# A change to a kernel

A Trainium2 kernel in raw Bass. Each change is traced through the code before it is run; then its result is given, and at the end why.

## The inputs

From the reference program:

~~~python
D_MODEL = 1024
BATCH = 1
SEQ = 1024
DEPTH = 1
DEC_BATCH = 8
DEC_SEQ = 1
PAST_LEN = 8192
PAGE_SIZE = 128
HEAD_DIM = 64
DSA_GROUPS = ((128, 1), (512, 4), (2048, 16))
DSA_HG = 4
DSA_NG = len(DSA_GROUPS)
DSA_HEADS = DSA_HG * DSA_NG
DSA_OUT = DSA_HG * HEAD_DIM
MLA_HEADS = 8
MLA_NOPE = 64
MLA_ROPE = 32
MLA_V = 64
MLA_Q_LORA = 384
MLA_KV_LORA = 256
MLA_ROW = MLA_KV_LORA + MLA_ROPE
MLA_OUT = MLA_HEADS * MLA_V
MLA_SCALE = (MLA_NOPE + MLA_ROPE) ** -0.5
ROPE_THETA = 10000.0
MEM_TOKENS = 256
MEM_HEADS = 4
MEM_HEAD_DIM = 64
MEM_WIDTH = MEM_HEADS * MEM_HEAD_DIM
D_FF = 4 * D_MODEL
REL_BUCKETS = 32
REL_MAX_DIST = 2048
EPS = 1e-6
Q_BLOCK = 128
IN_SIZES = (DSA_HEADS * HEAD_DIM,) * 3 + (MLA_Q_LORA, MLA_KV_LORA, MLA_ROPE, D_MODEL, D_MODEL)
IN_WIDTH = sum(IN_SIZES)
kernel_name = 'hybrid_dilated_mla_memory_decoder_step'
~~~

The reference program's inputs, by name, type and shape:

~~~text
x_prompt: float32 [1, 1024, 1024]
x_sample: float32 [8, 1, 1024]
mem_prompt: float32 [1, 256, 1024]
cache_dsa_w128: float32 [1, 8, 128, 2, 4, 64]
cache_dsa_w512: float32 [1, 8, 512, 2, 4, 64]
cache_dsa_w2048: float32 [1, 8, 2048, 2, 4, 64]
cache_mla: float32 [1, 640, 128, 288]
cache_mem_kv: float32 [1, 8, 256, 2, 4, 64]
page_table: int32 [8, 64]
rel_bias: float32 [32, 12]
g_mix: float32 [1, 1024]
w_in: float32 [1, 1024, 5024]
g_q: float32 [1, 384]
w_uq: float32 [1, 384, 768]
g_kv: float32 [1, 256]
w_uk: float32 [1, 256, 8, 64]
w_uv: float32 [1, 256, 8, 64]
w_pa: float32 [1, 256, 1024]
w_pb: float32 [1, 512, 1024]
w_o: float32 [1, 1024, 1024]
g_cross: float32 [1, 1024]
g_mem: float32 [1, 1024]
w_cq: float32 [1, 1024, 256]
w_ckv: float32 [1, 1024, 512]
w_co: float32 [1, 256, 1024]
g_mlp: float32 [1, 1024]
w_up: float32 [1, 1024, 4096]
w_down: float32 [1, 4096, 1024]
g_final: float32 [1024]
~~~

## The kernel

This version passes the check below. Parts that the changes do not touch are left out, as marked.

~~~python
from contextlib import ExitStack
import numpy as np
import concourse.bass as bass
from concourse import mybir
F32 = mybir.dt.float32
F32R = mybir.dt.float32r
I32 = mybir.dt.int32
ALU = mybir.AluOpType
ACT = mybir.ActivationFunctionType
AX_X = mybir.AxisListType.X
AX_XY = mybir.AxisListType.XY
P = 128
D = 1024
KD = D // P
SEQ = 1024
NB = 8
T = SEQ + NB
NT = 3
TC = T // NT
QT = SEQ // P
# ... lines 21 to 24 left out
NG = 3
HG = 4
HD = 64
TAPS = 128
GW = HG * HD
DSA_W = NG * GW
VROW = 3 * P - 1
# ... lines 32 to 34 left out
H = 8
# ... lines 36 to 38 left out
MLA_SCALE = (NOPE + ROPE) ** -0.5
# ... lines 40 to 49 left out
CG = 3
# ... lines 51 to 55 left out
MT = MEM // P
# ... lines 57 to 61 left out
QKV_CH = OFF_CQ // P
LAT_CH = (QL + KL) // P
C_ID, C_SWAP, C_CAUSAL, C_HM, C_E = 0, P, 2 * P, 3 * P, 3 * P + 8
C_FLIP = C_E + 8
C_W = C_FLIP + P
def sub(a, *dims):
    return bass.AP(tensor=a.tensor, offset=a.offset, ap=[list(a.ap[0])] + [list(d) for d in dims])
# ... lines 69 to 84 left out
        self.eng, self.sem, self.n = eng, sem, 0
# ... lines 86 to 111 left out
def stage_dsa(nc, ins, outs, dsa, upper, top, sem, sb, ps, mats, ones, qkvT, oaT, obT, rel_scr, rec_scr, s_out,
# ... lines 113 to 115 left out
    ident = mats[:, C_ID:C_ID + P]
# ... lines 117 to 126 left out
    HB = NB // 2
# ... lines 128 to 136 left out
        def _(pe):
            for c in range(QKV_CH):
                last = nc.tensor.transpose(ps[0:NB, 2 + c // 4, (c % 4) * P:(c % 4 + 1) * P],
                                           qkvT[:, c, SEQ:T], ident)
            last.then_inc(s_turned, 1)
        @block.gpsimd
        def _(pool):
            nc.gpsimd.memset(q_two[:].bitcast(F32), 0.0).then_inc(s_parts, 1)
            nc.gpsimd.tensor_tensor(pick_b[:], mats[0:LO + NB, C_ID:C_ID + NB], mats[0:LO + NB, C_ID + LO:C_ID + LO + NB],
                                    ALU.add).then_inc(s_parts, 1)
        @block.vector
        def _(dve):
            dve.wait_ge(s_turned, 1)
            flat = ps[0:NB, 2:7, :].rearrange("p b n -> p (b n)")
            nc.vector.tensor_copy(skv[:].rearrange("p a n -> p (a n)"), flat[:, 0:3 * DSA_W]).then_inc(s_copied, 1)
            dve.wait_ge(s_parts, 2)
            nc.vector.tensor_copy(q_two[0:NB, :], flat[:, 0:DSA_W]).then_inc(s_parts, 1)
            dve.wait_ge(s_parts, 3)
            nc.vector.tensor_tensor(q_two[LO:LO + NB, :], flat[:, 0:DSA_W], q_two[0:NB, :].bitcast(F32), ALU.subtract)
        @block.sync
        def _(sp):
            for f in range(2):
                load_taps(sp, f, 0)
            sp.wait_ge(s_copied, 1)
            for g, (w, _d) in enumerate(GROUPS):
                for which in range(2):
                    sp.dma_start(outs[f"s_dsa_w{w}"][0, :, w - 1, which].rearrange("b h d -> b (h d)"),
                                 skv[:, 1 + which, g * GW:(g + 1) * GW]).then_inc(s_kept, 16)
    with ExitStack() as st:
        NK = 4
        ROWS = NB * HG
# ... lines 168 to 171 left out
        stat = sb(st, "s_stat", [ROWS, 4])
# ... lines 173 to 187 left out
            def _(sp):
                for b in range(NB):
                    a = rel_scr[0:1, P - 1:P]
                    src = bass.AP(tensor=a.tensor, offset=a.offset, ap=[[VROW, HG], [HG * VROW, NG], [1, TAPS + 1]])
                    sp.dma_start(sbias[b * HG:(b + 1) * HG], src).then_inc(bias_in, 16)
                for f in range(2):
                    sp.wait_ge(k_used, (f + 1) * HB)
                    load_taps(sp, f, 1)
                sp.wait_ge(s_kept, 16 * 2 * NG)
            @block.gpsimd
            def _(pool):
                nc.gpsimd.memset(pd[:], 0.0).then_inc(cleared, 1)
# ... lines 200 to 250 left out
            def _(act):
                act.wait_ge(maxed, 1)
                nc.scalar.activation(sfull[:].rearrange("p g n -> p (g n)"), sfull[:].rearrange("p g n -> p (g n)"),
                                     ACT.Exp, bias=stat[:, 1:2], accum_out=stat[:, 2:3]).then_inc(s_exp, 1)
# ... lines 255 to 318 left out
        return bass.AP(tensor=a.tensor, offset=a.offset, ap=[[1, P], [VROW, HG], [1, n]])
    with ExitStack() as st:
        kst = sb(st, "kst", [P, 2, GW])
        turned, copied, k_copied = sem("kv_turned"), sem("kv_copied"), sem("k_copied_out")
# ... lines 323 to 326 left out
        def rows_of(g, i, which):
            w, d = GROUPS[g]
            buf = outs[f"p_dsa_w{w}"][0, 0][:, which].rearrange("r h d -> r (h d)")
            if g == 0:
                return buf
            if g == 1:
                return buf.rearrange("(n r) f -> r n f", r=d)[i // 2]
            return buf.rearrange("(n r) f -> r n f", r=d // 2)[i]
# ... lines 335 to 359 left out
            def _(act):
                for u in range(NUN):
                    act.wait_ge(turned, u + 1)
                    nc.scalar.activation(vtok[:, u, :], ps[:, u % 2, 256:512], ACT.Copy).then_inc(copied, 1)
                for g in range(2):
                    act.wait_ge(flipped, 2 * g + 2)
                    nc.scalar.activation(tab01[:, g].rearrange("p h n -> p (h n)"),
                                         ps[:, 2 + 2 * g:4 + 2 * g, :].rearrange("p a n -> p (a n)"), ACT.Copy)
                act.wait_ge(flipped, 5)
                nc.scalar.activation(tab2[:].rearrange("p h n -> p (h n)"), ps[:, 6, :], ACT.Copy)
            @block.vector
            def _(dve):
                for n, u in enumerate(kunits):
                    dve.wait_ge(turned, u + 1)
                    if n >= 2:
                        dve.wait_ge(k_stored[n % 2], n // 2 * 16)
                    nc.vector.tensor_copy(kst[:, n % 2, :], ps[:, 6 + n % 2, 0:GW]).then_inc(k_copied, 1)
# ... lines 377 to 399 left out
        maxed, probs, turned = sem("dsa_maxed"), sem("dsa_probs"), sem("dsa_turned")
        pt_a, pt_v, summed, moved = sem("dsa_pt_a"), sem("dsa_pt_v"), sem("dsa_summed"), sem("dsa_moved")
        with nc.Block() as block:
            @block.sync
            def _(sp):
                for u, (g, i, q, _prev, d) in enumerate(units):
                    sp.wait_ge(probs, u + 1)
                    if g == 0:
                        dst = rec_scr[i * P:(i + 1) * P, g, :]
                    elif g == 1:
                        dst = rec_scr[:, g, :].rearrange("(n r) f -> r n f", r=d)[i // 2, (i % 2) * P:(i % 2 + 1) * P]
                    else:
                        dst = rec_scr[:, g, :].rearrange("(n r) f -> r n f", r=d // 2)[i]
                    sp.dma_start(dst, rec[:, u, :]).then_inc(rec_out, 16)
# ... lines 414 to 523 left out
def stage_mla(nc, ins, outs, top, sem, sb, ps, mats, ones, gq, gkv, latT, lat, obT, part_scr, s_copy, end_phase,
              s_out, n_out,
              ident_n, eps, oaT, rec_scr, merge, qkvT, dsa, upper, row_of, sub_row):
    ident = mats[:, C_ID:C_ID + P]
# ... lines 528 to 532 left out
    BH = NB * H
# ... lines 534 to 549 left out
    sq = take([P, 3, T])
# ... lines 551 to 569 left out
    squared, added, sums, rooted, inverted = (sem("lat_squared"), sem("lat_added"), sem("lat_sums"), sem("lat_rooted"),
                                              sem("lat_inverted"))
# ... lines 572 to 574 left out
    made, drained = sem("slot_made"), sem("slot_drained")
# ... lines 576 to 587 left out
    with nc.Block() as block, nc.allow_non_contiguous_dma(reason="weights as they lie"):
# ... lines 589 to 613 left out
            def token_sums(a, squares):
                for i, lo in enumerate(tiles9):
                    last = nc.tensor.matmul(ps[:, 7 - a, i:i + 1], squares[:, lo:lo + P], ones[:, 0:1],
                                            start=True, stop=True, skip_group_check=True)
                last.then_inc(sums, 1)
# ... lines 619 to 739 left out
        def _(pool):
            nc.gpsimd.memset(qs[:], 0.0).then_inc(qs_zeroed, 1)
            n = 0
            for r, (f, g) in enumerate(rounds):
                if g:
                    pool.wait_ge(scaled, r + 1)
                    if n:
                        pool.wait_ge(w_added, n)
                    o = oaT[:, :, f * HC:(f + 1) * HC]
                    nc.gpsimd.tensor_tensor(o, o, o_of[g][:, :, f * HC:(f + 1) * HC], ALU.add).then_inc(w_added, 1)
                    n += 1
# ... lines 751 to 841 left out
        stat = sb(st, "mla_stat", [P, 4, 4])
# ... lines 843 to 845 left out
        inverted = sem("mla_inverted")
        turned = [sem("mla_turned_lo"), sem("mla_turned_hi")]
# ... lines 848 to 856 left out
            def _(sp):
                for j in range(UNIT):
                    t = ins["page_table"][0:1, j * UPB:j * UPB + 1]
                    sp.dma_start(row_of[j * SUB:(j + 1) * SUB, :].rearrange("s (b v) -> s b v", b=NB),
                                 bass.AP(tensor=t.tensor, offset=t.offset, ap=[[0, SUB], [NPAGES, NB], [1, UPB]])
                                 ).then_inc(tab_in, 16)
                for g, (w, _d) in enumerate(GROUPS):
                    src, dst = ins[f"cache_dsa_w{w}"][0], outs[f"s_dsa_w{w}"][0]
                    for b in range(NB):
                        sp.dma_start(dst[b, 0:w - 1].rearrange("r k h d -> (r k h d)"),
                                     src[b, 1:w].rearrange("r k h d -> (r k h d)")).then_inc(s_copy, 16)
# ... lines 868 to 1056 left out
    with ExitStack() as st:
# ... lines 1058 to 1068 left out
        turned, used = ([sem(f"smla_{x}{k}") for k in range(CG)] for x in ("rt_turned", "rt_used"))
# ... lines 1070 to 1083 left out
        with nc.Block() as block:
# ... lines 1085 to 1101 left out
            def _(pool):
                for u in range(1, NU):
                    if u >= UPB:
                        pool.wait_ge(valued, u - (UPB - 1))
                    pool.indirect_dma_start(
                        rows[u % UPB][:].rearrange("p n f -> p (n f)"), None, cache_rows,
                        bass.IndirectOffsetOnAxis(ap=row_of[:, u:u + 1], axis=0)).then_inc(landed[u % UPB], 16)
            @block.tensor
            def _(pe):
# ... lines 1111 to 1147 left out
                def unit(u, v):
                    first = isinstance(u, int) and u == 0
# ... lines 1150 to 1163 left out
            def _(act):
# ... lines 1165 to 1168 left out
                def exp(u):
# ... lines 1170 to 1172 left out
                    nc.scalar.activation(pr[half[s]].rearrange("p n i t -> p i n t"),
                                         ps[half[s], 0:4, 0:JN * SQ].rearrange("p i (n t) -> p i n t", n=JN), ACT.Exp,
                                         bias=negm[half[s], s:s + 1], scale=MLA_SCALE,
# ... lines 1176 to 1197 left out
            def _(dve):
                def turn(u, k):
                    v, n = u % UPB, CB // CG
                    if k == 0:
                        rows_in(dve, u // UPB, v)
                    at_least(dve, used[k], u)
                    nc.vector.transpose(rt[:, k * n:(k + 1) * n],
                                        rows[v][:, :, k * n * SQ:(k + 1) * n * SQ].rearrange("p n (c f) -> p c n f", c=n)
                                        ).then_inc(turned[k], 1)
# ... lines 1207 to 1225 left out
    with ExitStack() as st:
# ... lines 1227 to 1232 left out
        stat = sb(st, "mm_stat", [BH, 4])
# ... lines 1234 to 1240 left out
        shifted, weighed, done, turned = sem("mm_shifted"), sem("mm_weighed"), sem("mm_done"), sem("mm_turned")
        copied, unlat = sem("mm_copied"), sem("mm_unlat")
        with nc.Block() as block:
            @block.tensor
            def _(pe):
# ... lines 1246 to 1248 left out
                nc.tensor.transpose(ps[0:BH, 0, KL:ROW], qsc[0:ROPE, 2, :], ident_n(ROPE)).then_inc(q_turned, 1)
# ... lines 1250 to 1258 left out
                last.then_inc(turned, 1)
                pe.wait_ge(copied, 1)
# ... lines 1261 to 1266 left out
            def _(act):
                act.wait_ge(shifted, 1)
                nc.scalar.activation(w[:], m[:], ACT.Exp, bias=stat[:, 1:2], scale=MLA_SCALE).then_inc(weighed, 1)
            @block.vector
            def _(dve):
# ... lines 1272 to 1288 left out
                link(nc.vector.tensor_reduce(stat[:, 0:1], m[:], AX_X, ALU.max))
                nc.vector.tensor_scalar(stat[:, 1:2], stat[:, 0:1], -MLA_SCALE, None, ALU.mult).then_inc(shifted, 1)
# ... lines 1291 to 1293 left out
                link(nc.vector.tensor_reduce(stat[:, 2:3], wl[:], AX_X, ALU.add))
                link(nc.vector.reciprocal(stat[:, 3:4], stat[:, 2:3]))
                link(nc.vector.tensor_scalar(wn[:], w[:], stat[:, 3:4], None, ALU.mult))
                nc.vector.tensor_tensor(diag[:], sub(mats[0:BH, C_ID:C_ID + 1], [0, PARTS + 1 - HALF], [1, BH]),
# ... lines 1298 to 1305 left out
                dve.wait_ge(turned, 1)
                nc.vector.tensor_copy(olS[:], ps[:, 1:3, 0:BH]).then_inc(copied, 1)
                dve.wait_ge(unlat, 1)
                for odd in range(2):
                    nc.vector.tensor_copy(obT[VD * odd:VD * odd + VD, :, SEQ:T],
# ... lines 1311 to 1317 stand in the diff
    h_in = sem("h_in")
    def banks(s):
        return ps[:, 3 * s:3 * s + 3, 0:TC]
    def pieces(a):
        return a.rearrange("p (a t) -> p a t", a=NT)
    with ExitStack() as mg:
        mT = sb(mg, "mergedT", [P, KD, T])
        xnl = sb(mg, "gates_xn_lo", [P, KD, T], F32R)
        raw = sb(mg, "gate_w", [P, 2, KD, P])
        w_o = ins["w_o"][0].rearrange("(k p) n -> p k n", p=P)
        wo_landed = [sem("wo_landed0"), sem("wo_landed1")]
        with ExitStack() as st:
# ... lines 1330 to 1334 left out
            rstd = sb(st, "gates_rstd", [P, T])
# ... lines 1336 to 1341 left out
            w_in = ins["w_in"][0].rearrange("(k p) n -> p k n", p=P)
            w_pa = ins["w_pa"][0].rearrange("(k p) n -> p k n", p=P)
            w_pb = ins["w_pb"][0].rearrange("(k p) n -> p k n", p=P)
            with nc.Block() as block:
                @block.sync
                def _(sp):
                    def step(i):
                        for j, (off, w, kc) in enumerate(((OFF_GA, w_pa, 2), (OFF_GB, w_pb, 4))):
# ... lines 1350 to 1353 left out
                            sp.dma_start(raw[:, j], w_in[:, :, at(i * P + off, P)]).then_inc(landed[j], 16)
                    step(0)
                    sp.dma_start(rstd[:], rstd_scr).then_inc(rstd_in, 16)
                    with sp.Fori(1, KD) as i:
                        step(i)
                    for j in range(2):
                        sp.wait_ge(lo_made[j], KD)
                        sp.dma_start(raw[:, j], w_o[:, :, j * P:(j + 1) * P]).then_inc(wo_landed[j], 16)
                    sp.wait_ge(h_in, 16)
                @block.gpsimd
                def _(pool):
                    for k in range(KD):
                        pool.dma_start(xnl[:, k, :], xnl_scr[:, k, :]).then_inc(xnl_in[k], 16)
                    pool.dma_start(hT[:], x_scr).then_inc(h_in, 16)
                    pool.wait_ge(h_in, 16)
                @block.tensor
                def _(pe):
# ... lines 1371 to 1378 left out
                    def branch_product(i, j):
                        at_least(pe, w_in_p[j], i * 16 + 16)
                        at_least(pe, prod_read, i * 2 + j)
                        src, kc = (oaT, 2) if j == 0 else (obT, 4)
# ... lines 1383 to 1448 left out
        with ExitStack() as st:
# ... lines 1450 to 1455 left out
            summed = sem("h_summed")
            ssum, sq = oaT[:, 0], obT[:, 0:2]
            with nc.Block() as block:
                @block.sync
                def _(sp):
                    for c in range(2, KD):
                        s = c % 2
                        sp.wait_ge(lo_made[s], c // 2)
                        sp.dma_start(raw[:, s], w_o[:, :, c * P:(c + 1) * P]).then_inc(landed[s], 16)
# ... lines 1465 to 1503 left out
                    def add_square(c):
                        dve.wait_ge(squared, c + 1)
                        if c >= 2:
                            dve.wait_ge(summed, c - 1)
                        nc.vector.tensor_tensor(ssum, ssum, sq[:, c % 2], ALU.add).then_inc(summed, 1)
# ... lines 1509 to 1532 left out
    with ExitStack() as ca:
        rstd = oaT[:, 1]
# ... lines 1535 to 1558 left out
                def _(sp):
                    w_cq = ins["w_cq"][0].rearrange("(k p) n -> p k n", p=P)
                    sp.dma_start(wcq[:, :, 0:P], w_cq[:, :, 0:P]).then_inc(wcq_in[0], 16)
                    sp.dma_start(mem[:], ins["mem_prompt"][0].rearrange("(t p) d -> p t d", p=P)).then_inc(mem_in, 16)
                    sp.dma_start(wcq[:, :, P:GW], w_cq[:, :, P:GW]).then_inc(wcq_in[1], 16)
                    sp.dma_start(wkv[:], ins["w_ckv"][0].rearrange("(k p) n -> p k n", p=P)).then_inc(w_in, 16)
                    sp.wait_ge(kv_copied, MT)
                    sp.dma_start(outs["p_mem_kv"][0, 0].rearrange("(t p) a h d -> p t (a h d)", p=P), mkv[:]).then_inc(s_out, 16)
                    n_out[0] += 1
# ... lines 1568 to 1664 left out
        with ExitStack() as st:
            ROWS = NB * HG
            LO = 32
            HB = NB // 2
# ... lines 1669 to 1702 left out
            with nc.Block() as block:
                @block.sync
                def _(sp):
                    sp.dma_start(wco[:], ins["w_co"][0].rearrange("(k p) n -> p k n", p=P)).then_inc(wco_in, 16)
                    for b in range(NB):
                        sp.dma_start(kvt[:, b], ins["cache_mem_kv"][0, b].rearrange("(t p) a h d -> p t (a h d)", p=P)).then_inc(kv_in[b], 16)
                @block.gpsimd
                def _(pool):
                    nc.gpsimd.memset(q_two[:].bitcast(F32), 0.0).then_inc(s_set, 1)
                    nc.gpsimd.tensor_tensor(pick_b[:], mats[0:LO + NB, C_ID:C_ID + NB], mats[0:LO + NB, C_ID + LO:C_ID + LO + NB],
                                            ALU.add).then_inc(s_set, 1)
                    nc.gpsimd.memset(ptk[:], 0.0).then_inc(s_set, 1)
# ... lines 1715 to 1725 left out
                    def turn(u):
                        pe.wait_ge(normed, u + 1)
                        if u >= 1:
                            pe.wait_ge(pt_a, u)
                            pe.wait_ge(pt_v, u)
                        for h in range(HG):
                            for k in range(MT):
                                last = nc.tensor.transpose(ps[:, 4 + h // 2, ((h % 2) * MT + k) * P:((h % 2) * MT + k + 1) * P],
                                                           pr[:, u % 2, h, k * P:(k + 1) * P], ident)
                        last.then_inc(turned, 1)
# ... lines 1736 to 1812 left out
                def _(act):
# ... lines 1814 to 1824 left out
                    for u in range(QT + 1):
# ... lines 1826 to 1843 left out
                        if u == 7:
                            act.wait_ge(vs_turned, 1)
                            for h in range(HG):
                                out, src = sample_out(oh, h)
# ... lines 1848 to 1855 left out
                def _(dve):
                    link = Link(dve, own)
                    def front(u):
                        dve.wait_ge(scored, u + 1)
                        src = ps[:, 2 * (u % 2):2 * (u % 2) + 2, :].rearrange("p a (b n) -> p b a n", b=2)
# ... lines 1861 to 1882 left out
                    def add_square(c):
                        dve.wait_ge(squared, c + 1)
                        if c >= 2:
                            dve.wait_ge(h_summed, c - 1)
                        nc.vector.tensor_tensor(ssum, ssum, sq[:, c % 2], ALU.add).then_inc(h_summed, 1)
# ... lines 1888 to 1895 left out
                    for u in range(QT + 1):
# ... lines 1897 to 1905 left out
                        if u < QT:
                            dve.wait_ge(turned, u + 1)
                            if u >= 2:
                                dve.wait_ge(summed, u - 1)
# ... lines 1910 to 1916 left out
                        if u == NB // 2 - 1:
                            dve.wait_ge(s_scored_b, NB)
                            nc.vector.tensor_copy(s_stat[:, 3:4], ones[0:ROWS, 0:1]).then_inc(s_scored, 1)
# ... lines 1920 to 1937 left out
                    for h in range(HG):
                        out, src = sample_out(ol, h)
                        last = nc.vector.tensor_tensor(out, src, sample_out(oh, h)[0].bitcast(F32), ALU.subtract)
                    last.then_inc(oc_lo, 1)
                    for c in range(KD):
                        dve.wait_ge(made[c % 2], c // 2 + 1)
                        h = pieces(hT[:, c, :])
                        nc.vector.tensor_tensor(h, h, banks(c % 2), ALU.add).then_inc(added[c % 2], 1)
                        if c >= 2:
                            add_square(c - 1)
# ... lines 1948 to 1954 stand in the diff
        wh = sb(st, "mlp_w_hi", [P, 2, KD, P], F32R)
        wl = sb(st, "mlp_w_lo", [P, 2, KD, P], F32R)
        raw = oaT.rearrange("p c t -> p (c t)")[:, 0:2 * D].rearrange("p (s k n) -> p s k n", s=2, k=KD)
        sq = obT[:, 0:2, :]
        landed, hi_made, lo_made, made, drained = (
            [sem(f"mlp_{x}{s}") for s in range(2)] for x in ("landed", "w_hi", "w_lo", "made", "bank_read"))
        x_upper, x_lower, spread, rooted, inverted = (sem("mlp_x_hi"), sem("mlp_x_lo"), sem("mlp_spread"),
                                                sem("mlp_rooted"), sem("mlp_inverted"))
        h_squared, h_summed = sem("mlp_h_squared"), sem("mlp_h_summed")
        squared, u_hi, u_lo = sem("u_squared"), sem("mlp_u_hi"), sem("mlp_u_lo")
# ... lines 1965 to 1970 stand in the diff
                def step(i):
                    for j in range(2 * KD):
                        s = j % 2
                        at_least(sp, lo_made[s], i * KD + j // 2)
                        if j < KD:
                            src = w_up[:, :, at(i * D + j * P, P)]
                        else:
# ... lines 1978 to 1983 stand in the diff
                    for j in range(2 * KD):
                        s = j % 2
                        x_hi, x_lo = (xnh, xnl) if j < KD else (uh, ul)
                        at_least(pe, lo_made[s], i * KD + (j // 2 + 1))
                        at_least(pe, drained[s], i * KD + j // 2)
# ... lines 1989 to 1995 left out
                            last = product3(ps[:, 3 * s:3 * s + 3], wh[:, s, k, :], wl[:, s, k, :], x_hi, x_lo, k, KD - 1)
                        last.then_inc(made[s], 1)
                for t in range(NT):
                    if t == 2:
                        pe.wait_ge(rooted, 1)
# ... lines 2001 to 2006 stand in the diff
                    for k in range(lo, hi):
                        nc.scalar.activation(xnh[:, k], hT[:, k], ACT.Copy, scale=gains[:, 2, k:k + 1]).then_inc(x_upper, 1)
                def square(c):
                    act.wait_ge(drained[c % 2], NP * KD - KD // 2 + c // 2 + 1)
                    if c == 0:
                        act.wait_ge(spread, NT)
                    if c >= 3:
                        act.wait_ge(h_summed, c - 2)
                    nc.scalar.activation(ssum if c == 0 else sq[:, c % 2], hT[:, c], ACT.Square).then_inc(h_squared, 1)
                def step(i, last=False):
                    for j in range(2 * KD):
# ... lines 2018 to 2020 left out
                        nc.scalar.activation(wh[:, s], raw[:, s], ACT.Copy).then_inc(hi_made[s], 1)
# ... lines 2022 to 2025 left out
                        if 1 <= j <= KD:
                            at_least(act, squared, i * KD + j)
                            nc.scalar.activation(uh[:, j - 1], sq[:, 1 - s], ACT.Copy).then_inc(u_hi, 1)
                for t in range(NT):
                    act.wait_ge(spread, t + 1)
                    nc.scalar.activation(rstd[:, t * TC:(t + 1) * TC], ps[:, 6 + t % 2, 0:TC], ACT.Sqrt,
                                         bias=eps[:, 0:1], scale=1.0 / D).then_inc(rooted, 1)
                upper_x(0, 2)
                step(0)
                with act.Fori(1, NP - 1) as i:
# ... lines 2036 to 2041 stand in the diff
                    s = j % 2
                    at_least(dve, hi_made[s], i * KD + (j // 2 + 1))
                    at_least(dve, made[s], i * KD + j // 2)
                    nc.vector.tensor_tensor(wl[:, s], raw[:, s], wh[:, s].bitcast(F32), ALU.subtract).then_inc(lo_made[s], 1)
                def hidden(i, j):
# ... lines 2047 to 2052 left out
                    nc.vector.tensor_tensor(pieces(sq[:, s]), banks(s), pieces(rstd), ALU.mult).then_inc(drained[s], 1)
                    at_least(dve, drained[s], i * KD + (j // 2 + 1))
                    nc.vector.scalar_tensor_tensor(out=sq[:, s], in0=sq[:, s], scalar=0.0, in1=sq[:, s],
# ... lines 2056 to 2058 left out
                    nc.vector.tensor_tensor(ul[:, j], sq[:, s], uh[:, j].bitcast(F32), ALU.subtract).then_inc(u_lo, 1)
                def residual(i, j):
                    s = j % 2
                    at_least(dve, made[s], i * KD + (j // 2 + 1))
                    h = pieces(hT[:, j - KD])
                    nc.vector.tensor_tensor(h, h, banks(s), ALU.add).then_inc(drained[s], 1)
                def last_residual(m):
                    dve.wait_ge(made[1], m)
                    h = pieces(hT[:, KD - 1])
                    nc.vector.tensor_tensor(h, h, banks(1), ALU.add).then_inc(drained[1], 1)
                def lower_x(lo, hi):
                    for k in range(lo, hi):
                        dve.wait_ge(x_upper, k + 1)
                        nc.vector.scalar_tensor_tensor(out=xnl[:, k], in0=hT[:, k], scalar=gains[:, 2, k:k + 1],
                                                       in1=xnh[:, k].bitcast(F32), op0=ALU.mult,
                                                       op1=ALU.subtract).then_inc(x_lower, 1)
                def add_square(c):
                    dve.wait_ge(h_squared, c + 1)
                    if c >= 2:
                        dve.wait_ge(h_summed, c - 1)
                    nc.vector.tensor_tensor(ssum, ssum, sq[:, c % 2], ALU.add).then_inc(h_summed, 1)
                def step(i, last=False):
                    for j in range(2 * KD):
# ... lines 2082 to 2084 left out
                        if isinstance(i, int) and i == 0 and j == 1:
                            for t in range(NT):
                                dve.wait_ge(rooted, t + 1)
                                nc.vector.reciprocal(rstd[:, t * TC:(t + 1) * TC], rstd[:, t * TC:(t + 1) * TC]
                                                     ).then_inc(inverted, 1)
                            dve.wait_ge(inverted, NT)
# ... lines 2091 to 2093 left out
                            last_residual(i * KD)
                        if last and j >= KD + 3:
                            add_square(j - 2 - KD)
                lower_x(0, 2)
                step(0)
# ... lines 2099 to 2163 stand in the diff
        phase_sems = []
        def sem(name):
            phase_sems.append(nc.alloc_semaphore(name=name))
            return phase_sems[-1]
        def end_phase():
# ... lines 2169 to 2171 left out
        def sb(stack, name, shape, dt=F32):
            return stack.enter_context(nc.sbuf_tensor(name, shape, dt))
        def dram(name, shape):
            return nc.dram_tensor(name, shape, F32, kind="Internal").ap()
        ps = top.enter_context(nc.psum_tensor("ps", [P, 8, 512], F32))
        mats = sb(top, "mats", [P, C_W])
        ones = sb(top, "ones", [P, P])
        gains = sb(top, "gains", [P, 5, KD])
        gq = sb(top, "gq", [P, 3])
        gkv = sb(top, "gkv", [P, 2])
        eps = sb(top, "eps", [P, 1])
        xnh = sb(top, "xn_hi", [P, KD, T], F32R)
        ident = mats[:, C_ID:C_ID + P]
        x_scr = dram("x_scr", [P, KD, T])
        xnl_scr = dram("xnl_scr", [P, KD, T])
        rstd_scr = dram("rstd_scr", [P, T])
# ... lines 2188 to 2190 left out
        s_copy = top.enter_context(nc.semaphore("s_copy"))
        s_out = top.enter_context(nc.semaphore("s_out"))
        n_out = [0]
        def ident_n(n):
            return mats[0:n, C_ID:C_ID + n]
        def product3(out, w_hi, w_lo, x_hi, x_lo, k, last_k):
            for w, x, first, stop in ((w_hi, x_hi, k == 0, False), (w_hi, x_lo, False, False),
                                      (w_lo, x_hi, False, k == last_k)):
                for t in range(NT):
                    last = nc.tensor.matmul(out[:, t, 0:TC], w, x[:, k, t * TC:(t + 1) * TC], start=first, stop=stop)
            return last
        def norm_stage(name, src, dst, gain, chunks, lo=0, hi=T, pieces=NT, loads=None):
            width = (hi - lo) // pieces
            squared, summed, spread, rooted = (sem(f"{name}_{x}") for x in
                                               ("squared", "summed", "spread", "rooted"))
            own = sem(f"{name}_own")
            with ExitStack() as st:
                ssum = sb(st, f"{name}_ssum", [P, pieces, width])
                root = sb(st, f"{name}_root", [P, pieces, width])
                rstd = sb(st, f"{name}_rstd", [P, pieces, width])
                cols = [slice(lo + t * width, lo + (t + 1) * width) for t in range(pieces)]
                with nc.Block() as block:
                    if loads:
                        @block.sync
                        def _(sp):
                            loads(sp)
                    @block.scalar
                    def _(act):
                        for t in range(pieces):
                            nc.scalar.activation(dst[:, 0:chunks, cols[t]], src[:, 0:chunks, cols[t]],
                                                 ACT.Square).then_inc(squared, 1)
                        for t in range(pieces):
                            act.wait_ge(spread, t + 1)
                            nc.scalar.activation(root[:, t, :], ps[:, t, 0:width], ACT.Sqrt,
                                                 bias=eps[:, 0:1],
                                                 scale=1.0 / (chunks * P)).then_inc(rooted, 1)
                    @block.tensor
                    def _(pe):
                        for t in range(pieces):
                            pe.wait_ge(summed, t + 1)
                            nc.tensor.matmul(ps[:, t, 0:width], ones[:], ssum[:, t, :],
                                             start=True, stop=True).then_inc(spread, 1)
# ... lines 2233 to 2249 left out
        oaT = sb(top, "oaT", [P, 2, T])
        obT = sb(top, "obT", [P, 4, T])
# ... lines 2252 to 2256 left out
        xnl = sb(inp, "xn_lo", [P, KD, T], F32R)
        hT, squares = qkvT[:, QKV_CH - KD:QKV_CH], qkvT[:, 0:QT + 1, 0:D]
        rstd = oaT[:, 0, :]
        XS = 4
        xt = latT.rearrange("p c t -> p (c t)")[:, 0:XS * D].rearrange("p (s d) -> p s d", s=XS)
        with ExitStack() as st:
# ... lines 2263 to 2267 left out
            squared, rooted, inverted, spread = (sem("x_squared"), sem("x_rooted"), sem("x_inverted"),
# ... lines 2269 to 2273 left out
            with nc.Block() as block, nc.allow_non_contiguous_dma(reason="gains are short columns"):
                @block.sync
                def _(sp):
                    sp.dma_start(mats[:], ins["const_mats"]).then_inc(mats_in, 16)
                    for t in range(QT + 1):
                        n = P if t < QT else NB
                        src = ins["x_prompt"][0, t * P:(t + 1) * P, :] if t < QT else ins["x_sample"][:, 0, :]
                        if t >= XS:
                            sp.wait_ge(x_turned, t - XS + 1)
                            sp.wait_ge(squared, t - XS + 1)
                        sp.dma_start(xt[0:n, t % XS, :], src).then_inc(x_in[t % XS], 16)
                @block.scalar
                def _(act):
# ... lines 2287 to 2306 left out
                    nc.scalar.activation(rtok[:, 1], rtok[:, 0], ACT.Sqrt, bias=eps[:, 0:1],
                                         scale=1.0 / D).then_inc(rooted, 1)
# ... lines 2309 to 2357 left out
        with inp:
            raw = obT.rearrange("p c t -> p (c t)")[:, 0:2 * D].rearrange("p (s k n) -> p s k n", s=2, k=KD)
            wh = sb(inp, "win_hi", [P, 2, KD, P], F32R)
            wl = sb(inp, "win_lo", [P, 2, KD, P], F32R)
            landed, hi_made, lo_made, used, drained = (
# ... lines 2363 to 2370 left out
            def out_of(c):
                dst = qkvT[:, c, :] if c < QKV_CH else latT[:, c - QKV_CH, :]
                return dst.rearrange("p (a t) -> p a t", a=NT)
            with nc.Block() as block, nc.allow_non_contiguous_dma(reason="narrow rope columns"):
# ... lines 2375 to 2414 left out
                def _(act):
                    def upper(s, i, extra=0):
                        act.wait_ge(landed[s], i * 16 + 16 + extra)
                        at_least(act, used[s], i)
                        nc.scalar.activation(wh[:, s], raw[:, s], ACT.Copy).then_inc(hi_made[s], 1)
                    def upper_x(lo, hi):
                        for k in range(lo, hi):
                            nc.scalar.activation(xnh[:, k], hT[:, k], ACT.Copy, scale=gains[:, 0, k:k + 1]).then_inc(x_hi, 1)
# ... lines 2423 to 2432 left out
                def _(dve):
                    def lower(s, i):
                        dve.wait_ge(hi_made[s], i + 1)
                        at_least(dve, used[s], i)
                        nc.vector.tensor_tensor(wl[:, s], raw[:, s], wh[:, s].bitcast(F32),
                                                ALU.subtract).then_inc(lo_made[s], 1)
                    def lower_x(lo, hi):
                        for k in range(lo, hi):
                            dve.wait_ge(x_hi, k + 1)
                            nc.vector.scalar_tensor_tensor(out=xnl[:, k], in0=hT[:, k], scalar=gains[:, 0, k:k + 1],
                                                           in1=xnh[:, k].bitcast(F32), op0=ALU.mult,
                                                           op1=ALU.subtract).then_inc(x_lo, 1)
                    def drain(s, i, dst):
                        dve.wait_ge(used[s], i + 1)
                        nc.vector.tensor_tensor(dst, psv(s), rstd_pieces, ALU.mult).then_inc(drained[s], 1)
# ... lines 2448 to 2455 left out
                    with dve.Fori(1, HALF) as i:
                        lower(0, i)
                        dve.wait_ge(used[1], i)
                        nc.vector.tensor_tensor(qkv_chunk(i * 2 - 1), psv(1), rstd_pieces, ALU.mult).then_inc(drained[1], 1)
# ... lines 2460 to 2463 left out
                        drain(1, c // 2 - 1, out_of(c - 1))
                        lower(1, c // 2)
                        drain(0, c // 2, out_of(c))
                    drain(1, N_CH // 2 - 1, out_of(N_CH - 1))
        merge = stage_dsa(nc, ins, outs, dsa, upper, top, sem, sb, ps, mats, ones, qkvT, oaT, obT, rel_scr, rec_scr, s_out,
# ... lines 2469 to 2481 stand in the diff
        'w_pb', 'w_o', 'g_cross', 'g_mem', 'w_cq', 'w_ckv', 'w_co', 'g_mlp', 'w_up', 'w_down', 'g_final']
_OUTS = [('y_prompt', (1, SEQ, D)), ('y_sample', (NB, 1, D)),
         ('p_dsa_w128', (1, 1, 128, 2, HG, HD)), ('p_dsa_w512', (1, 1, 512, 2, HG, HD)),
         ('p_dsa_w2048', (1, 1, SEQ, 2, HG, HD)), ('p_mla_rows', (1, 1, SEQ, ROW)),
         ('p_mem_kv', (1, 1, MEM, 2, HG, HD)),
         ('s_dsa_w128', (1, NB, 128, 2, HG, HD)), ('s_dsa_w512', (1, NB, 512, 2, HG, HD)),
         ('s_dsa_w2048', (1, NB, 2048, 2, HG, HD)), ('s_mla_rows', (1, NB, 1, ROW))]
def constants():
    f = np.float32
    mats = np.zeros((P, C_W), f)
    mats[:, C_ID:C_ID + P] = np.eye(P)
    for p in range(P):
        mats[p, C_SWAP + (p ^ (ROPE // 2))] = 1
    q, k = np.arange(P)[:, None], np.arange(P)[None, :]
    mats[:, C_CAUSAL:C_CAUSAL + P] = np.where(k <= q, 0, -BIG)
    mats[:, C_FLIP:C_FLIP + P] = np.eye(P)[::-1]
    for c in range(2):
        for h in range(HG):
            mats[:, C_HM + c * HG + h] = (2 * c + np.arange(P) // HD) == h
    for b in range(NB):
        mats[0:NB * HG, C_E + b] = np.arange(NB * HG) // HG == b
    onehot = np.zeros((REL_BUCKETS + 1, NTAB, VROW), f)
    for g, (group, d) in enumerate(TABLES):
# ... lines 2505 to 2524 left out
def kernel(**inputs):
# ... lines 2526 to 2528 left out
    arrays, ins, outs = {}, {}, {}
    for name, a in [(n, inputs[n]) for n in _INS] + list(constants().items()):
        a = np.ascontiguousarray(a)
        arrays[f"in_{name}"] = a
        ins[name] = nc.dram_tensor(f"in_{name}", a.shape, mybir.dt.from_np(a.dtype), kind="ExternalInput").ap()
    for name, shape in _OUTS:
        outs[name] = nc.dram_tensor(f"out_{name}", shape, F32, kind="ExternalOutput").ap()
# ... lines 2536 to 2538 left out
~~~

## The check

Each version is built for the chip and then run in the instruction-level simulator with its race detector on. The run must end, and the outputs must be finite and agree with the reference within bounds. A version can fail by a data race, a semaphore race, a deadlock, NaN or inf, wrong values, a read of memory that it has not written, or a refusal by the build. The simulator fills memory that was never written with NaN and refuses most reads of bytes that still belong to an earlier tile. The race detector takes semaphore waits and drains, with what follows from them, as order. Queue order serves between TensorE's matmuls and transposes, except in the row-tile case below; on another engine it does not order a compute instruction's write after an earlier compute instruction's read, whatever the distance. It also counts as data races, when nothing orders them, two engines on one PSUM bank and 32-partition quadrant, reads included; two matmuls from different row tiles of one tiling mode into one bank and quadrant; and two Pool instructions in which different Q7 cores both read or both write the same 16 partitions, the cores being counted from each operand's start partition. A wait on an engine's compute instruction covers its earlier compute instructions. Most reads of SBUF or PSUM bytes last written under another tensor's name are refused, padding included.

## Change 1, to the kernel above

~~~diff
--- before.py
+++ after.py
@@ -1311,7 +1311,7 @@
                                           sub(ps[0:VD, 3, odd * NB:odd * NB + 1], [2 * NB, H // 2], [1, NB]))
     dsa.close()
     lat.close()
-def stage_rest(nc, ins, outs, top, sem, sb, ps, mats, ones, eps, gains, oaT, obT, x_scr, xnl_scr, rstd_scr, s_out, n_out, ident_n,
+def stage_rest(nc, ins, outs, top, sem, sb, ps, mats, ones, eps, gains, oaT, obT, x_scr, xnl_scr, rstd_scr, s_copy, s_out, n_out, ident_n,
                norm_stage, end_phase, xnh, product3):
     ident = mats[:, C_ID:C_ID + P]
     hT = sb(top, "hT", [P, KD, T])
@@ -1948,7 +1948,9 @@
                     add_square(KD - 1)
     end_phase()
     with ExitStack() as st:
-        xnl = sb(st, "mlp_xn_lo", [P, KD, T], F32R)
+        with ExitStack() as up:
+            xnl = sb(up, "mlp_xn_lo", [P, KD, T], F32R)
+        y = sb(st, "y", [P, QT + 1, D])
         ssum, rstd = obT[:, 2], obT[:, 3]
         uh = sb(st, "u_hi", [P, KD, T], F32R)
         ul = sb(st, "u_lo", [P, KD, T], F32R)
@@ -1965,6 +1967,15 @@
         w_up = ins["w_up"][0].rearrange("(k p) n -> p k n", p=P)
         w_down = ins["w_down"][0].rearrange("(k p) n -> p k n", p=P)
         NP = FF // D
+        gb = rstd[:, 0:D]
+        f_stat = sb(st, "final_stat", [P, 2, QT + 1])
+        Y_BANK = (6, 0, 4)
+        S_BANK = 2
+        STAT_COLS = ((P, slice(0, QT // 2)), (P, slice(QT // 2, QT)), (NB, slice(QT, QT + 1)))
+        g_in, f_summed, f_rooted, f_inverted = sem("g_final_in"), sem("f_summed"), sem("f_rooted"), sem("f_inverted")
+        y_turned, y_copied, y_out = sem("y_turned"), sem("y_copied"), sem("y_out")
+        def rows_of(t):
+            return P if t < QT else NB
         with nc.Block() as block:
             @block.sync
             def _(sp):
@@ -1978,6 +1989,16 @@
                             src = w_down[:, at(i * KD, KD), (j - KD) * P:(j - KD + 1) * P]
                         sp.dma_start(raw[:, s], src).then_inc(landed[s], 16)
                 steps(sp, NP, step)
+                g = ins["g_final"][0:1]
+                sp.wait_ge(drained[1], (NP - 1) * KD + KD // 2)
+                sp.dma_start(gb, bass.AP(tensor=g.tensor, offset=g.offset, ap=[[0, P], [1, D]])).then_inc(g_in, 16)
+                for t in range(QT + 1):
+                    sp.wait_ge(y_copied, t + 1)
+                    dst = outs["y_prompt"][0, t * P:(t + 1) * P, :] if t < QT else outs["y_sample"][:, 0, :]
+                    sp.dma_start(dst, y[0:rows_of(t), t]).then_inc(y_out, 16)
+                sp.wait_ge(s_copy, 16 * NG * NB)
+                sp.wait_ge(s_out, 16 * n_out[0])
+                sp.wait_ge(y_out, 16 * (QT + 1))
             @block.tensor
             def _(pe):
                 def step(i):
@@ -2001,6 +2022,34 @@
                     nc.tensor.matmul(ps[:, 6 + t % 2, 0:TC], ones[:], ssum[:, t * TC:(t + 1) * TC],
                                      start=True, stop=True).then_inc(spread, 1)
                 steps(pe, NP, step)
+                def turn(t, lo, hi):
+                    n = rows_of(t)
+                    for c in range(lo, hi):
+                        last = nc.tensor.transpose(ps[0:n, Y_BANK[t % 3] + c // 4, (c % 4) * P:(c % 4 + 1) * P],
+                                                   hT[:, c, t * P:t * P + n], ident)
+                    if hi == KD:
+                        last.then_inc(y_turned, 1)
+                def token_sums(t, src, first):
+                    n = rows_of(t)
+                    return nc.tensor.matmul(ps[0:n, S_BANK, t:t + 1], src[:, t * P:t * P + n], ones[:, 0:1],
+                                            start=first, stop=not first, skip_group_check=True)
+                pe.wait_ge(drained[0], NP * KD)
+                pe.wait_ge(drained[1], NP * KD - 1)
+                turn(0, 0, KD - 1)
+                pe.wait_ge(h_summed, KD - 2)
+                for t in range(QT + 1):
+                    token_sums(t, ssum, True)
+                pe.wait_ge(drained[1], NP * KD)
+                turn(0, KD - 1, KD)
+                pe.wait_ge(h_squared, KD)
+                for t in range(QT + 1):
+                    last = token_sums(t, sq[:, (KD - 1) % 2], False)
+                    if t in (QT // 2 - 1, QT - 1, QT):
+                        last.then_inc(f_summed, 1)
+                for t in range(1, QT + 1):
+                    if t >= 3:
+                        pe.wait_ge(y_copied, t - 2)
+                    turn(t, 0, KD)
             @block.scalar
             def _(act):
                 def upper_x(lo, hi):
@@ -2036,6 +2085,10 @@
                     step(i)
                 step(NP - 1, True)
                 square(KD - 1)
+                for m, (n, cols) in enumerate(STAT_COLS):
+                    act.wait_ge(f_summed, m + 1)
+                    nc.scalar.activation(f_stat[0:n, 0, cols], ps[0:n, S_BANK, cols], ACT.Sqrt, bias=eps[0:n, 0:1],
+                                         scale=1.0 / D).then_inc(f_rooted, 1)
             @block.vector
             def _(dve):
                 def split(i, j):
@@ -2099,65 +2152,23 @@
                 with dve.Fori(1, NP - 1) as i:
                     step(i)
                 step(NP - 1, True)
+                add_square(KD - 2)
                 last_residual(NP * KD)
-                add_square(KD - 2)
-                add_square(KD - 1)
-    with ExitStack() as st:
-        y = sb(st, "y", [P, 2, D])
-        gb = sb(st, "g_final_rows", [P, D])
-        stat = sb(st, "final_stat", [P, 2, QT + 1])
-        g_in, summed, rooted, inverted = sem("g_final_in"), sem("f_summed"), sem("f_rooted"), sem("f_inverted")
-        turned, copied = sem("y_turned"), sem("y_copied")
-        y_out = [sem("y_out0"), sem("y_out1")]
-        with nc.Block() as block:
-            @block.tensor
-            def _(pe):
-                for t in range(QT + 1):
-                    n = P if t < QT else NB
-                    last = nc.tensor.matmul(ps[0:n, 7, t:t + 1], ssum[:, t * P:t * P + n], ones[:, 0:1],
-                                            start=True, stop=True)
-                last.then_inc(summed, 1)
-                for t in range(QT + 1):
-                    n = P if t < QT else NB
-                    if t >= 2:
-                        pe.wait_ge(copied, t - 1)
-                    for c in range(KD):
-                        last = nc.tensor.transpose(ps[0:n, 2 * (t % 2) + c // 4, (c % 4) * P:(c % 4 + 1) * P],
-                                                   hT[:, c, t * P:t * P + n], ident)
-                    last.then_inc(turned, 1)
-            @block.scalar
-            def _(act):
-                act.wait_ge(summed, 1)
-                for n, cols in ((P, slice(0, QT)), (NB, slice(QT, QT + 1))):
-                    nc.scalar.activation(stat[0:n, 0, cols], ps[0:n, 7, cols], ACT.Sqrt, bias=eps[0:n, 0:1],
-                                         scale=1.0 / D).then_inc(rooted, 1)
-            @block.vector
-            def _(dve):
-                dve.wait_ge(rooted, 2)
-                for n, cols in ((P, slice(0, QT)), (NB, slice(QT, QT + 1))):
-                    nc.vector.reciprocal(stat[0:n, 1, cols], stat[0:n, 0, cols]).then_inc(inverted, 1)
-                dve.wait_ge(inverted, 2)
                 dve.wait_ge(g_in, 16)
                 for t in range(QT + 1):
-                    n = P if t < QT else NB
-                    dve.wait_ge(turned, t + 1)
-                    if t >= 2:
-                        dve.wait_ge(y_out[t % 2], 16 * (t // 2))
+                    n = rows_of(t)
+                    if t in (0, QT // 2, QT):
+                        m = t // (QT // 2)
+                        cols = STAT_COLS[m][1]
+                        dve.wait_ge(f_rooted, m + 1)
+                        nc.vector.reciprocal(f_stat[0:n, 1, cols], f_stat[0:n, 0, cols]).then_inc(f_inverted, 1)
+                        dve.wait_ge(f_inverted, m + 1)
+                    dve.wait_ge(y_turned, t + 1)
+                    lo = Y_BANK[t % 3]
+                    dst = y[0:n, t]
                     nc.vector.scalar_tensor_tensor(
-                        out=y[0:n, t % 2, :].rearrange("p (a n) -> p a n", a=2),
-                        in0=ps[0:n, 2 * (t % 2):2 * (t % 2) + 2, :], scalar=stat[0:n, 1, t:t + 1],
-                        in1=gb[0:n].rearrange("p (a n) -> p a n", a=2), op0=ALU.mult, op1=ALU.mult).then_inc(copied, 1)
-            @block.sync
-            def _(sp):
-                g = ins["g_final"][0:1]
-                sp.dma_start(gb[:], bass.AP(tensor=g.tensor, offset=g.offset, ap=[[0, P], [1, D]])).then_inc(g_in, 16)
-                for t in range(QT + 1):
-                    n = P if t < QT else NB
-                    sp.wait_ge(copied, t + 1)
-                    dst = outs["y_prompt"][0, t * P:(t + 1) * P, :] if t < QT else outs["y_sample"][:, 0, :]
-                    sp.dma_start(dst, y[0:n, t % 2, :]).then_inc(y_out[t % 2], 16)
-                sp.wait_ge(y_out[0], 16 * (QT // 2 + 1))
-                sp.wait_ge(y_out[1], 16 * (QT // 2))
+                        out=dst.rearrange("p (a n) -> p a n", a=2), in0=ps[0:n, lo:lo + 2, :], scalar=f_stat[0:n, 1, t:t + 1],
+                        in1=gb[0:n].rearrange("p (a n) -> p a n", a=2), op0=ALU.mult, op1=ALU.mult).then_inc(y_copied, 1)
 def build(nc, ins, outs):
     top = ExitStack()
     with top:
@@ -2469,13 +2480,8 @@
                   n_out, ident_n)
         stage_mla(nc, ins, outs, top, sem, sb, ps, mats, ones, gq, gkv, latT, lat, obT, part_scr, s_copy, end_phase, s_out, n_out,
                   ident_n, eps, oaT, rec_scr, merge, qkvT, dsa, upper, row_of, sub_row)
-        stage_rest(nc, ins, outs, top, sem, sb, ps, mats, ones, eps, gains, oaT, obT, x_scr, xnl_scr, rstd_scr, s_out, n_out,
+        stage_rest(nc, ins, outs, top, sem, sb, ps, mats, ones, eps, gains, oaT, obT, x_scr, xnl_scr, rstd_scr, s_copy, s_out, n_out,
                    ident_n, norm_stage, end_phase, xnh, product3)
-        with nc.Block() as block:
-            @block.sync
-            def _(sp):
-                sp.wait_ge(s_copy, 16 * NG * NB)
-                sp.wait_ge(s_out, 16 * n_out[0])
         end_phase()
 _INS = ['x_prompt', 'x_sample', 'mem_prompt', 'cache_dsa_w128', 'cache_dsa_w512', 'cache_dsa_w2048', 'cache_mla',
         'cache_mem_kv', 'page_table', 'rel_bias', 'g_mix', 'w_in', 'g_q', 'w_uq', 'g_kv', 'w_uk', 'w_uv', 'w_pa',
~~~

### Trace

1. The hunks in order.
 - `stage_rest` takes `s_copy`.
 - `xnl` goes into a stack `up` that closes at once; `y` becomes `[P, QT + 1, D]` and is allocated next.
 - New names: `gb = rstd[:, 0:D]`, `f_stat`, `Y_BANK = (6, 0, 4)`, `S_BANK = 2`, `STAT_COLS`, new semaphores, `rows_of`.
 - The sync queue loads `gb`, stores nine `y` tiles and ends with waits on `s_copy`, `s_out`, `y_out`.
 - TensorE gains `turn` and a two-round `token_sums` in bank 2.
 - ScalarE gains three Sqrt reads of bank 2.
 - VectorE runs `add_square(KD - 2)` before `last_residual`, drops `add_square(KD - 1)`, and produces `y`.
 - The separate final block and the tail block in `build` go; the call passes `s_copy`.

2. Space, in bytes per partition. `mats` 528·4 = 2112, `ones` 512, `gains` 160, `gq`/`gkv`/`eps` 24, `xnh` 33024, `oaT` 8256, `obT` 16512, `hT` 33024. Then `y` 9·1024·4 = 36864, `uh` and `ul` 66048, `wh` and `wl` 16384, `f_stat` 72. The printed sum is 212992, which is 208 KiB exactly. The Trainium skill (SBUF) gives about 208 KiB usable. Padding by the allocator and any top-level tensor in the omitted lines are not shown, so a refusal is possible but does not follow from the printed lines.

3. Does `y` damage `xnl`? `up` has closed, so `y` takes that address. The last reader of `xnl` is the TensorE product at `j < KD` of step `NP - 1`. The first write of `y` waits `y_turned >= 1`, whose transpose is issued after all products on TensorE. The `xnl` reads thus precede the `y` writes. Each `y[0:n, t]` is written over all 1024 columns before `y_copied` reaches `t + 1`, and the store reads only `y[0:rows_of(t), t]`. Nine slots mean no slot is reused. This closes.

4. Does the `gb` load overwrite `rstd` too early? Sync waits `drained[1] >= (NP-1)*KD + KD//2`, that is 3·8+4 = 28. In step 3, `last_residual(24)` brings the count to 24 and hidden chunks 1, 3, 5, 7 bring it to 28. Chunk 7 is the last hidden one, and a wait on VectorE's instruction covers chunk 6 before it. Residuals do not read `rstd`. VectorE waits `g_in >= 16` before using `gb`, and the bytes stay under the name `obT`. Closed.

5. The sums' operands. `add_square(1)` to `add_square(5)` come from `j = 11..15`, and `add_square(6)` gives `h_summed = 6`. TensorE waits `h_summed >= KD - 2` = 6, so `ssum` holds chunks 0 to 6. `square(7)` waits `drained[1] >= 32`, met by `last_residual(32)`, and writes `sq[:, 1]`; its `h_summed >= 5` wait protects the earlier reader. TensorE waits `h_squared >= 8`. The square of chunk 7 is therefore present.
 Could moving `add_square(6)` hang? It needs `square(6)`, which waits `drained[0] >= 32`, residual 14, already issued. No cycle is visible.

6. Banks at the start of the tail. `drained[0] >= 32` frees banks 0 to 2, and `drained[1] >= 31` covers residual 13. `turn(0, 0, 7)` writes banks 6 and 7 and reads `hT` chunks 0 to 6; chunk 7 follows `drained[1] >= 32`. Banks 6 and 7 last held `spread`; ScalarE read them for `rooted`, and TensorE's later products depend on those roots through VectorE's `drained`. Tile 1 uses banks 0 and 1, tile 2 banks 4 and 5 after the last drain, and tile 3 returns to 6 and 7 after `y_copied >= 1`. None of these is bank 2. Closed.

7. The accumulation in bank 2. Round one issues `start=first` = True for `t = 0..8`, each writing column `t`. The Trainium skill (PSUM) states that such a first matmul clears the written bits of the whole 2 KiB bank over every quadrant it writes, and leaves the data. Column 0 is written at `t = 0`; at `t = 1` its bit is cleared. After `t = 7` only column 7 has its bit set. `t = 8` writes 8 partitions, clearing quadrant 0 and leaving only column 8 set there; quadrants 1 to 3 keep column 7.
 Round two has `start=False`. At `t = 0` the bit is clear in all quadrants, so the output overwrites: column 0 holds the squares of chunk 7 alone. A middle trip, `t = 4`, is the same. At `t = 7` quadrants 1 to 3 accumulate and quadrant 0 overwrites; at `t = 8` the sum accumulates. `skip_group_check=True` restores no bit. So nearly every token's mean square covers one chunk of eight and `y` comes out finite and too large by roughly √8. That is wrong values on every schedule.

8. Is bank 2 free when ScalarE reads it? `last.then_inc(f_summed, 1)` fires at `t = 3`, `7`, `8`. ScalarE does `act.wait_ge(f_summed, 1)` and reads `ps[0:128, 2, 0:4]`, all four quadrants of bank 2. TensorE, after `t = 3`, goes straight on to `t = 4, 5, 6, 7` writing `ps[0:128, 2, 4..7]` and `t = 8` writing `ps[0:8, 2, 8]`. Is there a wait on `f_rooted` between them on TensorE? None: the next wait is `y_copied` at `t = 3` of the `turn` loop, after all of the sums. The matmuls at `t = 4..7` and the first Sqrt therefore have no order in either direction. Disjoint columns do not help, since the check counts bank and quadrant, reads included. The second read, columns 4:8 after `f_summed >= 2`, is likewise unordered with `t = 8` in quadrant 0.

9. The remaining places. The first reciprocal follows `f_rooted >= 1` and is itself waited for; `m = t // 4` gives 0, 1, 2 at `t = 0, 4, 8`. The combined multiply has one PSUM tensor input and one SBUF input, legal for VectorE. The final sync waits include `y_out >= 144`, nine stores of 16, and the removed `s_copy` and `s_out` waits reappear.

10. Weighing. Two faults rest on printed lines: overwritten partial sums, visible only on comparison of outputs, and an unordered ScalarE read beside TensorE writes in bank 2. The race detector meets the second during the run, before outputs are compared, and no semaphore orders it on any schedule. The exact space total leaves a smaller chance of a refusal. The forecast is a data race by PSUM bank conflict.

Verdict before the run: it fails with a data race (chance of passing: 3 in 100).

### Result

The version was refused by the build.

~~~text
AssertionError: ran out of SBUF while allocating tensor mlp_w_lo (dt.float32r[128, 2, 8, 128]); need 8192B, have 8032B (base=221312, top=229344)
  line 2542, in kernel: build(nc, ins, outs)
  line 2483, in build: stage_rest(nc, ins, outs, top, sem, sb, ps, mats, ones, eps, gains, oaT, obT, x_scr, xnl_scr, rstd_scr, s_copy, s_out, n_out,
  line 1958, in stage_rest: wl = sb(st, "mlp_w_lo", [P, 2, KD, P], F32R)
  line 2184, in sb: return stack.enter_context(nc.sbuf_tensor(name, shape, dt))
~~~

## Trying a fix

The message refuses `mlp_w_lo`: 8192 bytes per partition needed, 8032 left between base 221312 and top 229344, so 160 short before `f_stat` adds 72. The change set it off with `y` as `[P, QT + 1, D]`: 36864 bytes, 3840 above the 33024 of `xnl`. Merely giving `y` eight tiles of `D` would take 32768 bytes and let `u_hi` overlap the last 256 bytes of `xnl`, still being read. A repair must keep the whole of `xnl`; this one houses the ninth tile elsewhere. `xnl` viewed as F32 holds eight; the dead staging bytes of `raw` in `oaT` hold the sample tile without slot reuse. Behind the refusal stand the two bank-2 faults of steps 7 and 8: with two rounds in one bank `start` belongs only on the first matmul, and here ScalarE is made to follow the last.

~~~diff
--- before.py
+++ after.py
@@ -1949,7 +1949,6 @@
     end_phase()
     with ExitStack() as st:
-        with ExitStack() as up:
-            xnl = sb(up, "mlp_xn_lo", [P, KD, T], F32R)
-        y = sb(st, "y", [P, QT + 1, D])
+        xnl = sb(st, "mlp_xn_lo", [P, KD, T], F32R)
+        y = xnl[:].bitcast(F32)
         ssum, rstd = obT[:, 2], obT[:, 3]
         uh = sb(st, "u_hi", [P, KD, T], F32R)
@@ -1975,4 +1974,6 @@
         g_in, f_summed, f_rooted, f_inverted = sem("g_final_in"), sem("f_summed"), sem("f_rooted"), sem("f_inverted")
         y_turned, y_copied, y_out = sem("y_turned"), sem("y_copied"), sem("y_out")
+        def y_rows(t):
+            return y[:, t, 0:D] if t < QT else oaT[0:NB, 0, 0:D]
         def rows_of(t):
             return P if t < QT else NB
@@ -1996,5 +1997,5 @@
                     sp.wait_ge(y_copied, t + 1)
                     dst = outs["y_prompt"][0, t * P:(t + 1) * P, :] if t < QT else outs["y_sample"][:, 0, :]
-                    sp.dma_start(dst, y[0:rows_of(t), t]).then_inc(y_out, 16)
+                    sp.dma_start(dst, y_rows(t)).then_inc(y_out, 16)
                 sp.wait_ge(s_copy, 16 * NG * NB)
                 sp.wait_ge(s_out, 16 * n_out[0])
@@ -2033,5 +2034,5 @@
                     n = rows_of(t)
                     return nc.tensor.matmul(ps[0:n, S_BANK, t:t + 1], src[:, t * P:t * P + n], ones[:, 0:1],
-                                            start=first, stop=not first, skip_group_check=True)
+                                            start=first and t == 0, stop=not first, skip_group_check=True)
                 pe.wait_ge(drained[0], NP * KD)
                 pe.wait_ge(drained[1], NP * KD - 1)
@@ -2045,6 +2046,5 @@
                 for t in range(QT + 1):
                     last = token_sums(t, sq[:, (KD - 1) % 2], False)
-                    if t in (QT // 2 - 1, QT - 1, QT):
-                        last.then_inc(f_summed, 1)
+                last.then_inc(f_summed, 1)
                 for t in range(1, QT + 1):
                     if t >= 3:
@@ -2087,5 +2087,5 @@
                 square(KD - 1)
                 for m, (n, cols) in enumerate(STAT_COLS):
-                    act.wait_ge(f_summed, m + 1)
+                    act.wait_ge(f_summed, 1)
                     nc.scalar.activation(f_stat[0:n, 0, cols], ps[0:n, S_BANK, cols], ACT.Sqrt, bias=eps[0:n, 0:1],
                                          scale=1.0 / D).then_inc(f_rooted, 1)
@@ -2166,5 +2166,5 @@
                     dve.wait_ge(y_turned, t + 1)
                     lo = Y_BANK[t % 3]
-                    dst = y[0:n, t]
+                    dst = y_rows(t)
                     nc.vector.scalar_tensor_tensor(
                         out=dst.rearrange("p (a n) -> p a n", a=2), in0=ps[0:n, lo:lo + 2, :], scalar=f_stat[0:n, 1, t:t + 1],
~~~

The base before `mlp_w_lo` falls to 217472; that tensor and `f_stat` end near 225736, below 229344. The first `start` clears bank 2 in all quadrants, later columns overwrite and round two accumulates. One `f_summed` increment after the last sum orders every Sqrt. `oaT` is dead by the ninth tile, its readers ordered through `lo_made` and `made`. The F32 view of `xnl` and left-out lines of the residual order are the remaining risks, both modest. Chance of passing: 86 in 100.

The patched version was refused by the build.

~~~text
DOES NOT COMPILE: [INTERNAL_ERROR] [NCC_INLA001] Unhandled exception with message: === BIR verification failed ===
Reason: Instruction output is consumed by FP32r matmult I-10723 but is not rounded to FP32r
Instruction: I-13951
Opcode: TensorScalarPtr
Instruction Source: (TensorScalarPtr: I-13951)Source Kernel "kernel:"File "kernel.py",line 2169
Output index: 0
Argument AP:
Access Pattern: [[8256,128],[1,1024]]
Offset: 0
Memory Location: {mlp_xn_lo}@SB<0,110208>(128x33024)#Internal DebugInfo: <mlp_xn_lo||[128, 8, 1032]>
[cut]
~~~

### A second try, on top of the first

The first try ended the allocation refusal, but its patch brought a new fault: the F32 view. The message names a `TensorScalarPtr` whose output is in `mlp_xn_lo`, 1024 elements at offset 0. That is the final `scalar_tensor_tensor` writing `y` tile 0 in plain F32. The same memory location feeds the FP32r products through `xnl`, so the verifier wants every writer there rounded, although these writes come after the last product. The `oaT` tile is not involved, as that tensor is F32. One repair is the same bytes under a separate F32 tensor, which is what the stack `up` of the change supplied. `y` must then be exactly as large as `xnl`, `[P, KD, T]`, 33024 bytes, so that `u_hi` starts beyond it. The message is cut after the memory location.

~~~diff
--- before.py
+++ after.py
@@ -1949,6 +1949,7 @@
     end_phase()
     with ExitStack() as st:
-        xnl = sb(st, "mlp_xn_lo", [P, KD, T], F32R)
-        y = xnl[:].bitcast(F32)
+        with ExitStack() as up:
+            xnl = sb(up, "mlp_xn_lo", [P, KD, T], F32R)
+        y = sb(st, "y", [P, KD, T])
         ssum, rstd = obT[:, 2], obT[:, 3]
         uh = sb(st, "u_hi", [P, KD, T], F32R)
~~~

`y` now has its own F32 location over the bytes of `xnl`, so no unrounded write is counted against the products, and the space total stays the same. Its writes still follow the last `xnl` read through `y_turned`, and each row stored from `y` is wholly written under the name `y`. What remains is whether use of `xnl` after `up` closes is accepted, and the run itself, including bank 2, which has not yet been reached. Chance of passing: 85 in 100.

The patched version passed the check.

The run shows that the tensors fit, that the build accepts the separate F32 location over the bytes of `xnl`, and that the tail passes; it was not run on a chip. The patch cures the shortage. The bank-2 hunks were never tested alone. Given up: the early Sqrts of columns 0 to 7 beside the later sums. "wants every writer there rounded" overreaches: the message names one `TensorScalarPtr` output. "exactly as large as `xnl`" overreaches too: `y` had to be no smaller than `xnl`, and some 3600 bytes below the top were still free.

## Why change 1 failed

The allocator in the builder decides: each tensor of a stack that is still open needs its own bytes below the top. Before the change `y` was `[P, 2, D]`, 8192 bytes, in a later stack opened after this one had closed, so it never counted beside `u_hi`, `u_lo` and the `mlp_w` pair. Closing `up` frees only what `xnl` held; the hole serves `y` up to that size, and the excess shifts each later tensor.

The second refusal has another rule, from the build's verifier: a `TensorScalarPtr` output in a location that an FP32r matmul consumes must be rounded to FP32r. It goes by location, so order after the last product did not excuse it, and a separate F32 tensor over the same bytes did.

On a chip. The build refuses this version, so no program exists and nothing reaches a chip.

The trace in hindsight. Step 2 formed the right sum, 212992, and found it equal to the quoted limit with nothing over. It then closed on "does not follow from the printed lines". It named padding and unprinted tensors, either of which breaks a sum with no slack, and still gave them little weight. Before `xnl` the printed sizes come to 93624, while the second message places `mlp_xn_lo` at 110208. The 16584 between is likely the 16384 scratch plus 200 bytes of padding and unprinted tensors.

Step 2 listed `y` at 36864 bytes, but neither it nor step 3 set that against the 33024 of the `xnl` whose place it takes. Step 10 ranked the run's race above the build, which comes first.

Steps 7 and 8 stand by the code and the PSUM page, but no run reached them: the change was refused by the build, and the patched version mends both before its first run. Its pass shows that the mended sums agree with the reference, not what the unmended ones would have done.

To carry over. When a buffer moves into a stack that already holds large tensors, total every tensor live there, compare it with the allocator's limit, and where the printed tensors alone already fill it, rank a refusal by the build, which comes before any run, above a race.
